# A change to a kernel

A Trainium2 kernel in raw Bass. Each change is traced through the code before it is run; then its result is given, and at the end why.

## The inputs

From the reference program:

~~~python
D_MODEL = 1024
BATCH = 1
SEQ = 512
DEPTH = 1
DEC_BATCH = 1
DEC_SEQ = 256
PAST_LEN = 128
SSM_EXPAND = 2
D_INNER = SSM_EXPAND * D_MODEL
SSM_HEAD_DIM = 64
SSM_HEADS = D_INNER // SSM_HEAD_DIM
SSM_GROUPS = 8
HEADS_PER_GROUP = SSM_HEADS // SSM_GROUPS
D_STATE = 128
CONV_K = 5
CHUNK = 128
CONV_CH = D_INNER + 2 * SSM_GROUPS * D_STATE
DT_MIN = 1e-3
DT_MAX = 1e-1
POOL_WIDTH = D_MODEL
POOL_WINDOWS = (2, 4, 8, 16)
POOL_GROUPS = len(POOL_WINDOWS)
POOL_GROUP_DIM = POOL_WIDTH // POOL_GROUPS
N_EXPERTS = 16
CAPACITY_FACTOR = 2
EXPERT_FF = 2816
EPS = 1e-6
IN_COLS = D_INNER + CONV_CH + 2 * SSM_HEADS + POOL_WIDTH + 2 * D_MODEL
kernel_name = "hybrid_ssd_pool_ec_encoder"
~~~

The reference program's inputs, by name, type and shape:

~~~text
x_prompt: float32 [1, 512, 1024]
x_sample: float32 [1, 256, 1024]
norm_mix_w: float32 [1, 1024]
w_in: float32 [1, 1024, 9280]
conv_w: float32 [1, 5, 4096]
conv_b: float32 [1, 4096]
dt_bias_f: float32 [1, 32]
dt_bias_b: float32 [1, 32]
a_log_f: float32 [1, 32]
a_log_b: float32 [1, 32]
d_skip: float32 [1, 32]
ssm_norm_w: float32 [1, 2048]
w_ssm_out: float32 [1, 2048, 1024]
w_pool: float32 [1, 4, 256, 256]
pool_scale: float32 [1, 1024]
w_o: float32 [1, 1024, 1024]
norm_ffn_w: float32 [1, 1024]
w_router: float32 [1, 1024, 16]
w_gate: float32 [1, 16, 1024, 2816]
w_up: float32 [1, 16, 1024, 2816]
w_down: float32 [1, 16, 2816, 1024]
norm_final_w: float32 [1024]
~~~

## The kernel

This version passes the check below. Parts that the changes do not touch are left out, as marked.

~~~python
from contextlib import ExitStack
import concourse.bass as bass
from concourse import mybir
F32 = mybir.dt.float32
F32R = mybir.dt.float32r
I32 = mybir.dt.int32
U32 = mybir.dt.uint32
ALU = mybir.AluOpType
ACT = mybir.ActivationFunctionType
AX_X = mybir.AxisListType.X
P = 128
D = 1024
KD = D // P
SEQS = (512, 256)
T = sum(SEQS)
NT = T // P
NTP = SEQS[0] // P
G = 8
H = 4
HD = 64
GW = H * HD
NH = 2 * G * H
TAPS = 5
CONV_IN = 2 + SEQS[0] + 4 + SEQS[1] + 2
CONV_OUT = CONV_IN - (TAPS - 1)
NQ = 4
WINDOWS = (2, 4, 8, 16)
# ... lines 28 to 35 left out
E = 16
# ... lines 37 to 39 left out
FT = 2816 // P
UNITS = (2,) * 11
NU = len(UNITS)
RAW = 3
UT = max(UNITS)
TURN_AT = 5
UW = UT * P * (2 * KD + KD)
EPS = 1e-6
ACUM, DT, DTDE, DS, DC = range(5)
LOG_TERMS = 9
DEC = 3
STATE_STEPS = ((0, 3), (1, 2), (2, 1), (4, 5))
STATE_FROM = (None, 0, 1, None)
# ... lines 53 to 58 left out
def three(a_hi, a_lo, b_hi, b_lo):
    return (a_hi, b_hi), (a_hi, b_lo), (a_lo, b_hi)
def per_head(ap):
    return ap.unsqueeze(2).to_broadcast([P, H, HD])
class Steps:
    def __init__(self, eng, sem, base=0):
        self.eng, self.sem, self.base, self.n = eng, sem, base, 0
    def __call__(self, ins):
        ins.then_inc(self.sem, 1)
        self.n += 1
        self.eng.wait_ge(self.sem, self.base + self.n)
class Alloc:
    def __init__(self, nc, ctx, held=None, cleared=()):
        self.nc, self.ctx, self.held, self.cleared = nc, ctx, held or ctx, list(cleared)
    def sb(self, name, shape, dt=F32):
        return self.ctx.enter_context(self.nc.sbuf_tensor(name, shape, dt))
    def ps(self, name, shape):
        return self.ctx.enter_context(self.nc.psum_tensor(name, shape, F32))
    def sem(self, name):
        return self.cleared.pop() if self.cleared else self.held.enter_context(self.nc.semaphore(name))
    def sems(self, *names):
        return [self.sem(n) for n in names]
def load_unit(sp, A, raw, s_raw, e, u):
# ... lines 82 to 85 left out
    sp.dma_start(raw[:, slot, 0:w], src).then_inc(s_raw[slot], 16)
def mixer(nc, block, signals, A, cst, acs, ys, us, gx, h2, xa, prob, idx, held, e_raw, s_eraw):
    with ExitStack() as ctx:
        a = Alloc(nc, ctx, signals)
        ident, tri_f, tri_b, ones, neg_half = cst
        h_hi, h_lo, edge, pscale, nw, fo, raw, wx_hi, wx_lo = held
        with ExitStack() as scan:
            b = Alloc(nc, scan)
            room = b.sb("room", [P, 4 * 2 * POOL_IN])
            wz_hi, wz_lo = (b.sb(n, [P, 2, KD * P], F32R) for n in ("wz_hi", "wz_lo"))
            head_tab = b.sb("head_tab", [P, G, 5, NT, 2 * H])
            conv_tab = b.sb("conv_tab", [P, G, 4 * (TAPS + 1)])
            skip_tab = b.sb("skip_tab", [P, G, H])
            with ExitStack() as first:
# ... lines 100 to 105 stand in the diff
                rstd_x = e.sb("rstd_x", [P, NT])
                bias = e.sb("bias", [P, NH])
                alog = e.sb("alog", [P, NH])
                ea = e.sb("ea", [P, NH])
                v, r, ex, z, q, p, dt, dA, acum, tot = (e.sb(f"h_{n}", [P, NT, NH])
                                                        for n in ("v", "r", "e", "z", "q", "p", "dt", "dA", "acum", "tot"))
# ... lines 112 to 160 left out
        pad = room[:, 0:2 * CONV_IN].rearrange("p (s n) -> p s n", s=2)
# ... lines 162 to 169 left out
        pp = [a.ps(f"pp{i}", [P, 1024]) for i in range(2)]
        ptr_bank, pdg_bank = (a.ps(n, [P, 512]) for n in ("ptr", "pdg"))
        off_banks = a.ps("off_banks", [P, 1024])
# ... lines 173 to 176 left out
        p_bc = off_banks[:, 0:T]
        p_dt, p_f, p_b, p_tot = (t[:, 0:NT * NH].rearrange("p (c n) -> p c n", c=NT)
# ... lines 179 to 190 left out
        m_par, s_ysp, s_wh, s_wl = a.sems("m_par", "s_ysp", "s_wh", "s_wl")
        s_raw = a.sems("s_raw0", "s_raw1")
        m_up = a.sems("m_up0", "m_up1")
        s_yld = a.sems(*[f"s_yld{g}" for g in range(G - 1)])
        s_gt = a.sems("s_gt0", "s_gt1")
        s_yh, s_yl, s_yl7, s_ga, s_gb, s_mg, s_mh, s_ml = a.sems(
            "s_yh", "s_yl", "s_yl7", "s_ga", "s_gb", "s_mg", "s_mh", "s_ml")
        s_bc = a.sems(*[f"s_bc{i}" for i in range(DEC)])
        s_zero, s_go, s_cpar, s_fe, s_head = a.sems("s_zero", "s_go", "s_cpar", "s_fe", "s_head")
        m_fo = a.sems("m_fo0", "m_fo1")
        s_upz, s_win, s_edge, s_pool, s_ph, s_pl = a.sems(
            "s_upz", "s_win", "s_edge", "s_pool", "s_ph", "s_pl")
        s_proj, s_pad, s_tap0, s_tap, s_conv, s_tanh, s_u = a.sems("s_proj", "s_pad", "s_tap0", "s_tap", "s_conv", "s_tanh", "s_u")
        s_zt, s_zs = a.sems("s_zt", "s_zs")
        s_tr, s_xb, s_cbm, s_ct, s_xw = a.sems("s_tr", "s_xb", "s_cbm", "s_ct", "s_xw")
        s_ust, s_stm, s_st = a.sems("s_ust", "s_stm", "s_st")
        s_rel, s_seg, s_exp, s_wf, s_wb, s_m, s_y = a.sems("s_rel", "s_seg", "s_exp", "s_wf", "s_wb", "s_m", "s_y")
        s_ycs, s_yc, s_yz = a.sems("s_ycs", "s_yc", "s_yz")
        s_sq, s_rs, s_yn, s_yt, s_yte = a.sems("s_sq", "s_rs", "s_yn", "s_yt", "s_yte")
        s_wo = [None, None, *a.sems(*[f"r_wo{k}" for k in range(2, KD)])]
        s_x, s_xa, s_h2 = (a.sems(f"{n}0", f"{n}1") for n in ("r_x", "r_xa", "r_h2"))
        m_c, m_n, m_pr, m_pr2, s_woh, s_wol, s_wrn, s_init = a.sems(
            "r_c", "r_n", "r_pr", "r_pr2", "r_woh", "r_wol", "r_wrn", "r_init")
        s_o, s_x2, s_sq2, s_rs2, s_h, s_t, s_ht, s_l, s_mx, s_nb, s_e, s_den, s_pr = a.sems(
# ... lines 215 to 228 stand in the diff
            return t.rearrange("p c (g d h) -> p c g d h", g=G, d=2)[:, :, :, d, :]
        def is0(g):
            return g == 0
        def weight(g, m):
            if m < 2:
                return m if g == 0 else 8 * g - 2 + m
            return 8 * g + m if g == 0 else 8 * g + m - 2
# ... lines 236 to 239 left out
        def projected(g, j):
            base = 0 if g == 0 else 8 * g - 2
            return base + j + (1 if j < 4 or g == 0 else 3)
# ... lines 243 to 253 left out
        def unit_done(n):
# ... lines 255 to 262 left out
            return (projected(g, 2 + m) if m < 2 else projected(g, 5) if m < 4
                    else filled(2 * (g - 1) + m - 4) if m < 6 else projected(g + 1, m - 6))
        def before(n):
            g, m = divmod(n, 8)
            if n < 8 * G - 2 and (m in (2, 3) if g else m in (4, 5)):
                return unit_done(n - 8) if g > 1 else projected(0, 5) if g else None
# ... lines 269 to 283 left out
            return 4 * P if ssm_weight(0) > n >= 8 * G - 2 and not isinstance(LAST[n - (8 * G - 2)], int) else KD * P
        OUTPUTS = last_outputs("p0") + 2
        def unit(n, half):
            return ((wz_hi, wz_lo) if parted(n) else (wx_hi, wx_lo))[half][:, n % 2, 0:width(n)]
        def probs_of(lo, hi):
# ... lines 289 to 306 stand in the diff
                sp.dma_start(raw[:, n % 2, 0:width(n)], src).then_inc(s_raw[n % 2], 16)
# ... lines 308 to 314 stand in the diff
                load(weight(g, 1), A["w_x"][g, 1])
                for m in range(2, 6):
                    load(weight(g, m), A["w_x"][g, m])
                load_fill(2 * g - 2)
                load_fill(2 * g - 1)
            for x in LAST:
                if isinstance(x, int):
                    load_fill(x)
                else:
                    load(pool_weight(int(x[1])), A["w_p"][int(x[1])])
            for n in range(2 * KD):
                load(ssm_weight(n), A["w_s"][n])
            for k in range(2):
                load(ssm_weight(2 * KD + k), A["w_o"][k])
# ... lines 329 to 335 left out
            sp.wait_ge(s_proj, summed(2 * KD - 1))
# ... lines 337 to 341 left out
            sp.dma_start(nffn[:], A["norm_ffn"].partition_broadcast(P)).then_inc(m_n, 16)
# ... lines 343 to 359 left out
        def _(pool):
            def load_bc(gs, c):
                if not (is0(gs) and c < DEC):
                    pool.wait_ge(s_y, 6 * gs + (c - DEC + 1))
                elif c == 0:
                    pool.wait_ge(m_acs, 32)
# ... lines 366 to 368 left out
            def ssd(gs):
# ... lines 370 to 372 left out
                pool.sem_inc(s_go, 1)
                for lo, hi in ((0, NTP), (NTP, NT)):
                    col = chunk_col(lo)
                    ins = pool.tensor_copy(ct[:, lo:hi, :].rearrange("p c n -> p (c n)"),
                                           u[:, 3, col:col + (hi - lo) * P])
                ins.then_inc(s_ct, 1)
# ... lines 379 to 400 left out
            def group_rstd(gs):
                pool.wait_ge(s_sq, 6 * gs + NT)
                pool.sem_inc(s_go, 1)
                rs = Steps(pool, s_rs, 2 * gs)
                rs(pool.tensor_scalar(ssq[:], ssq[:], 1.0 / GW, EPS, ALU.mult, ALU.add))
# ... lines 406 to 412 left out
            def load_up(n):
                q = POOL_ORDER[n]
                if n >= 2:
                    pool.wait_ge(s_pool, n - 1)
                for lo, hi, at in ((0, SEQS[0], POOL_AT[0]), (SEQS[0], T, POOL_AT[1])):
                    pool.dma_start(up[n % 2][:, :, at:at + hi - lo],
                                   us[2 * q:2 * q + 2, :, lo:hi].rearrange("i p t -> p i t")).then_inc(m_up[n % 2], 16)
# ... lines 420 to 425 stand in the diff
            row(pool.tensor_scalar(ssq_x[:], ssq_x[:], 1.0 / D, EPS, ALU.mult, ALU.add))
            pool.wait_ge(s_neg, 1)
            row(pool.tensor_tensor(rstd_x[:], ssq_x[:], neg_half[:], ALU.pow))
            for c in range(DEC):
                load_bc(0, c)
# ... lines 431 to 437 left out
            pool.sem_inc(s_go, 1)
# ... lines 439 to 450 left out
            pool.sem_inc(s_go, 1)
# ... lines 452 to 463 left out
            pool.sem_inc(s_go, 1)
# ... lines 465 to 467 left out
            pool.sem_inc(s_go, 1)
            pool.tensor_tensor(wr[:], wr[:], nffn_c[:].unsqueeze(2).to_broadcast([P, KD, E]), ALU.mult).then_inc(s_wrn, 1)
            pool.wait_ge(s_proj, summed(2 * KD - 1))
            pool.sem_inc(s_go, 1)
            for sem in prepared:
                pool.sem_clear(sem)
# ... lines 474 to 480 left out
        def _(act):
            def high(n):
                act.wait_ge(s_raw[n % 2], 16 * (n // 2 + 1))
                if before(n):
                    act.wait_ge(s_proj, before(n))
                act.activation(unit(n, 0), raw[:, n % 2, 0:width(n)], ACT.Copy).then_inc(s_wh, 1)
            def fill_out(k):
                n = fo_index(k)
                act.wait_ge(s_proj, filled(k))
# ... lines 490 to 507 left out
            def pool_out(q, i):
# ... lines 509 to 511 left out
                act.activation(out_buf[out_slot(n)], pp[n % 2][:, 0:T], ACT.Copy,
                               scale=pscale[:, 2 * q + i:2 * q + i + 1]).then_inc(s_fe, 1)
# ... lines 514 to 519 left out
            def to_pad(g, j):
                act.wait_ge(s_proj, projected(g, j))
                if not (is0(g) and j < 2):
                    act.wait_ge(s_conv, 4 * g + (j - 1))
                act.activation(pad[:, j % 2, 2:2 + SEQS[0]], pp[j % 2][:, 0:SEQS[0]], ACT.Copy)
                act.activation(pad[:, j % 2, 6 + SEQS[0]:6 + T], pp[j % 2][:, SEQS[0]:T], ACT.Copy)\
                   .then_inc(s_pad, 1)
            def first_tap(g, j):
                w0 = j * (TAPS + 1)
                if j == 0 and not is0(g):
                    act.wait_ge(s_tr, 6 * g)
                    act.wait_ge(s_ct, g)
                act.wait_ge(s_pad, 4 * g + (j + 1))
                act.activation(u[:, j, :], pad[:, j % 2, 0:CONV_OUT], ACT.Identity,
                               scale=conv_tab[:, g, w0:w0 + 1], bias=conv_tab[:, g, w0 + TAPS:w0 + TAPS + 1])\
                   .then_inc(s_tap0, 1)
            def tanh_conv(g, j):
                act.wait_ge(s_conv, 4 * g + (j + 1))
                if not (is0(g) and j < 2):
                    act.wait_ge(s_u, 4 * g + (j - 1))
                act.activation(th[:, j % 2, :], u[:, j, :], ACT.Tanh).then_inc(s_tanh, 1)
            def tanh_z(g, j):
                lo, hi = (0, NTP) if j == 4 else (NTP, NT)
                act.wait_ge(s_proj, projected(g, j))
                if not is0(g):
                    act.wait_ge(s_yz, 6 * g + (hi - NT))
                act.activation(zs[:, lo:hi, :].rearrange("p c w -> p (c w)"), pp[j % 2][:, 0:(hi - lo) * GW],
                               ACT.Tanh, scale=0.5).then_inc(s_zt, 1)
# ... lines 548 to 555 left out
            def span(gs, c):
                act.wait_ge(s_bc[c % DEC], 16 * NT // DEC * gs + 16 * (c // DEC + 1))
                act.wait_ge(s_head, 1)
                for h in range(H):
                    ins = act.activation(dec[:, c % DEC, 0, h, :], dec[:, c % DEC, 0, h, :], ACT.Relu,
                                         scale=-1.0, bias=head_tab[:, gs, ACUM, c, h:h + 1])
# ... lines 562 to 581 left out
            def y_high(g):
# ... lines 583 to 585 left out
                for i in range(2):
                    act.activation(y_hi[g][:, i, :], y_lo[g][:, i, :].bitcast(F32), ACT.Copy,
                                   scale=nw[:, 2 * g + i:2 * g + i + 1]).then_inc(s_yh, 1)
            def y_high_turned(c):
                g = G - 1
                act.wait_ge(s_yt, 6 * g + (c + 1))
                for i in range(2):
                    ins = act.activation(y_hi[g][:, i, c * P:(c + 1) * P], pyt7[c % 2][:, i * P:(i + 1) * P], ACT.Copy,
# ... lines 594 to 768 left out
            def wo_high(k):
                act.wait_ge(s_wo[k], 16)
                act.activation(wo_hi[k], wo_raw[k], ACT.Copy).then_inc(s_woh, 1)
# ... lines 772 to 776 left out
            def row_turned(t):
# ... lines 778 to 780 left out
                act.activation(hhT[:, t % 2].rearrange("p k n -> p (k n)"), p_t[:], ACT.Copy).then_inc(s_ht, 1)
            def softmax_exp(t):
                act.wait_ge(s_nb, 1 if t < NTP else 2)
                act.activation(prob[:, t, :], p_l[:, t * E:(t + 1) * E], ACT.Exp, bias=mxl[:, t:t + 1],
                               scale=rstd_r[:, t:t + 1], accum_out=den[:, t:t + 1]).then_inc(s_e, 1)
            def sums_out(lo, hi):
                for d, sign in enumerate((1.0, -1.0)):
                    rows_d = slice(d * G * H, (d + 1) * G * H)
# ... lines 789 to 846 stand in the diff
                both(g, g - 1, g - 2 if g > 1 else None)
            last(G - 1, G - 2)
            for t in range(NTP):
                row_square(t)
                row_turned(t)
# ... lines 852 to 862 left out
        def _(pe):
            def channels(g, j, part):
                if part == 0:
                    if j >= 2:
                        pe.wait_ge(s_pad, 4 * g + (j - 1))
                    elif not is0(g):
                        pe.wait_ge(s_zs, 2 * g + (j - 1))
                    pe.wait_ge(s_wl, weight(g, j) + 1)
                rows(j, weight(g, j), part)
            def rows(slot, n, part):
                n0, n1 = (SEQS[0], T) if part == 2 else (0, SEQS[0])
# ... lines 874 to 877 left out
                if part == 2:
                    mm.then_inc(s_proj, 1)
            def fill(k, part):
                if part == 0:
                    if k < EARLY:
                        pe.wait_ge(s_pad, 4 * (k // 2 + 1) + 3 + k % 2)
# ... lines 884 to 887 left out
                    pe.wait_ge(s_wl, fill_weight(k) + 1)
                rows(k if k < EARLY else EARLY + last_outputs(k), fill_weight(k), part)
            def pool_map(n, i):
# ... lines 891 to 893 left out
                pe.wait_ge(s_wl, pool_weight(q) + 1)
# ... lines 895 to 901 left out
                mm.then_inc(s_proj, 1)
            def gate_rows(g, c):
                j, part = (4, c) if c < NTP else (5, c - NTP)
                if part == 0:
                    if is0(g):
                        pe.wait_ge(s_pad, j - 1)
                    else:
                        pe.wait_ge(s_fe, 2 * (g - 1) + j - 3)
                    pe.wait_ge(s_wl, weight(g, 5) + 1)
                for k in range(KD):
                    cols = slice(k % (KD // 2) * GW, (k % (KD // 2) + 1) * GW)
                    for i, (h, w) in enumerate(three(h_hi, h_lo, wz_hi, wz_lo)):
                        mm = pe.matmul(pp[j % 2][:, part * GW:(part + 1) * GW],
                                       h[:, k, c * P:(c + 1) * P], w[:, k // (KD // 2), cols],
                                       start=(k == 0 and i == 0), stop=(k == KD - 1 and i == 2))
                if c in (NTP - 1, NT - 1):
                    mm.then_inc(s_proj, 1)
# ... lines 919 to 961 left out
            def turn_y(gy, c):
# ... lines 963 to 969 left out
                to = pyt7[c % 2] if gy == G - 1 else pyt
                for i in range(2):
                    mm = pe.transpose(to[:, i * P:(i + 1) * P], y[:, c, i * P:(i + 1) * P], ident[:])
                mm.then_inc(s_yt, 1)
            def both(g, gs, gy):
# ... lines 975 to 981 stand in the diff
                states(gs, 0)
                channels(g, 2, 1)
                states(gs, 1)
                channels(g, 2, 2)
                states(gs, 2)
                channels(g, 3, 0)
                states(gs, 3)
                channels(g, 3, 1)
                output(gs, 0)
                channels(g, 3, 2)
# ... lines 992 to 1000 left out
                gate_rows(g, 0)
                output(gs, 4)
                gate_rows(g, 1)
                gate_rows(g, 2)
# ... lines 1005 to 1065 left out
            def keep_warm(n, to):
                for _ in range(n):
                    pe.matmul(to, ident[:], ident[:], start=True, stop=True)
            def rows_out(t, k0, k1):
                if k0 == 0:
                    pe.wait_ge(*((s_ga, KD - 1 + t) if t < 2 else (s_x2, t - 1)))
                for k in range(k0, k1):
                    pe.wait_ge(s_ml, k + 1)
                    pe.wait_ge(*((s_wl, ssm_weight(2 * KD + k) + 1) if k < 2 else (s_wol, k - 1)))
# ... lines 1075 to 1095 left out
            def residual():
# ... lines 1097 to 1119 left out
                for b in range(NTP):
                    mm = pe.transpose(p_s[0:E, b * P:(b + 1) * P], prob[:, b, :], ident[:])
# ... lines 1122 to 1131 left out
                pe.wait_ge(s_picks, 1)
                pe.transpose(p_s[0:CAPS[0], 256:256 + E], picks[0:E, :], ident[0:E, 0:E])
                pe.wait_ge(s_pb, 1)
                for b in range(NT - NTP):
                    mm = pe.transpose(p_s[0:ROWS, b * P:(b + 1) * P], pblk[:, b, :], ident[:])
                mm.then_inc(s_pt, 1)
# ... lines 1138 to 1172 stand in the diff
                    mm = pe.matmul(t[:, c, :], w[:], dA[:, c, :], start=True, stop=True)
            mm.then_inc(s_cum, 1)
            for c in range(NTP):
                for d, w in enumerate((tri_f, tri_b)):
# ... lines 1177 to 1191 stand in the diff
            last(G - 1, G - 2)
            residual()
        @block.vector
        def _(dve):
            def low(n):
                dve.wait_ge(s_wh, n + 1)
                dve.tensor_tensor(unit(n, 1), raw[:, n % 2, 0:width(n)], unit(n, 0).bitcast(F32), ALU.subtract)\
                   .then_inc(s_wl, 1)
            sums = Steps(dve, s_win)
            def pool_sum(n, s):
# ... lines 1202 to 1211 left out
                sums(dve.tensor_tensor(dst[:, :, 0:length], src[:, :, 0:length], src[:, :, shift:shift + length],
                                       ALU.add))
            def pool_in(n):
# ... lines 1215 to 1219 left out
                for at, length in zip(POOL_AT, SEQS):
                    left = src[:, :, at - half:at]
                    ins = dve.tensor_tensor(left, left, edge[:, q, 0:half].unsqueeze(1).to_broadcast([P, 2, half]),
                                            ALU.mult)
                    if half > 1:
                        right = src[:, :, at + length - 2 * half + 1:at + length - half]
                        ins = dve.tensor_tensor(right, right,
                                                edge[:, q, half:w - 1].unsqueeze(1).to_broadcast([P, 2, half - 1]),
                                                ALU.mult)
                ins.then_inc(s_edge, 1)
                dve.wait_ge(s_edge, n + 1)
                for at, lo, length in zip(POOL_AT, (0, SEQS[0]), SEQS):
                    ins = dve.scalar_tensor_tensor(out=pooled[1 - q % 2][:, :, lo:lo + length],
                                                   in0=src[:, :, at - half:at - half + length], scalar=1.0 / w,
                                                   in1=src_in[:, :, at:at + length], op0=ALU.mult, op1=ALU.subtract)
                ins.then_inc(s_pool, 1)
# ... lines 1236 to 1239 left out
            def conv(g, j, k0=1, k1=TAPS):
                w0 = j * (TAPS + 1)
                for k in range(k0, k1):
                    if k == 1:
                        dve.wait_ge(s_tap0, 4 * g + (j + 1))
                    else:
                        dve.wait_ge(s_tap, (TAPS - 2) * (4 * g + j) + k - 1)
                    ins = dve.scalar_tensor_tensor(out=u[:, j, :], in0=pad[:, j % 2, k:k + CONV_OUT],
                                                   scalar=conv_tab[:, g, w0 + k:w0 + k + 1], in1=u[:, j, :],
                                                   op0=ALU.mult, op1=ALU.add)
                    ins.then_inc(s_tap if k < TAPS - 1 else s_conv, 1)
            def silu(g, j):
                dve.wait_ge(s_tanh, 4 * g + (j + 1))
                dve.wait_ge(s_conv, 4 * g + (j + 1))
                dve.scalar_tensor_tensor(out=u[:, j, :], in0=th[:, j % 2, :], scalar=1.0, in1=u[:, j, :],
                                         op0=ALU.add, op1=ALU.mult).then_inc(s_u, 1)
            def gate(g, j):
                lo, hi = (0, NTP) if j == 4 else (NTP, NT)
                dve.wait_ge(s_zt, 2 * g + (j - 3))
                flat = zs[:, lo:hi, :].rearrange("p c w -> p (c w)")
                dve.scalar_tensor_tensor(out=flat, in0=flat, scalar=1.0, in1=pp[j % 2][:, 0:(hi - lo) * GW],
                                         op0=ALU.add, op1=ALU.mult).then_inc(s_zs, 1)
# ... lines 1262 to 1267 left out
            def y_low_turned(c):
                g = G - 1
                dve.wait_ge(s_yte, 6 * g + (c + 1))
                for i in range(2):
                    ins = dve.scalar_tensor_tensor(out=y_lo[g][:, i, c * P:(c + 1) * P], in0=pyt7[c % 2][:, i * P:(i + 1) * P],
# ... lines 1273 to 1304 left out
            def weighted(gs, c):
                dve.wait_ge(s_wf, 6 * gs + (c + 1))
                for h in range(H):
                    ins = dve.scalar_tensor_tensor(out=mat[:, c, h, :], in0=cbm[:, c, 1, :],
# ... lines 1309 to 1311 left out
            def spans(gs, c):
                dve.wait_ge(s_rel, 6 * gs + (c + 1))
                for h in range(H):
                    ins = dve.scalar_tensor_tensor(out=dec[:, c % DEC, 0, h, :], in0=dec[:, c % DEC, 1, h, :],
# ... lines 1316 to 1322 left out
            def carry(gs, k):
# ... lines 1324 to 1330 left out
                for d, c in enumerate(STATE_STEPS[k]):
                    ins = dve.tensor_tensor(heads(stt[:, d, :]), heads(st[:, STATE_FROM[k], d, :]),
# ... lines 1333 to 1337 left out
            def combine(gs, c, ycs):
# ... lines 1339 to 1341 left out
                for d in dirs:
                    ins = dve.tensor_tensor(heads(off[:, d, :]), heads(poff[:, d, :]),
# ... lines 1344 to 1518 left out
            def add(t):
# ... lines 1520 to 1536 left out
            def softmax(part, between=None):
                lo, hi = (0, NTP) if part == 0 else (NTP, NT)
# ... lines 1539 to 1546 left out
                dve.wait_ge(s_e, hi)
                dve.reciprocal(den[:, lo:hi], den[:, lo:hi]).then_inc(s_den, 1)
                dve.wait_ge(s_den, part + 1)
                if part:
                    dve.tensor_tensor(pblk[:, :, 32:ROWS], prob[:, lo:hi, :],
                                      den[:, lo:hi].unsqueeze(2).to_broadcast([P, hi - lo, E]), ALU.mult).then_inc(s_pb, 1)
                dve.tensor_tensor(prob[:, lo:hi, :], prob[:, lo:hi, :],
                                  den[:, lo:hi].unsqueeze(2).to_broadcast([P, hi - lo, E]), ALU.mult).then_inc(s_pr, 1)
# ... lines 1555 to 1557 left out
            def values(part):
                r, n, _ = chosen(part)
# ... lines 1560 to 1563 left out
            def top(part, i):
                r, n, _ = chosen(part)
                ch(dve.max(tops[r, 8 * i:8 * i + 8], (left if i else pt)[r, 0:n]))
            def found(part, i):
                r, n, _ = chosen(part)
                ch(dve.max_index(place[r, 8 * i:8 * i + 8], tops[r, 8 * i:8 * i + 8], (left if i else pt)[r, 0:n]))
            def dropped(part, i):
                r, n, _ = chosen(part)
# ... lines 1572 to 1577 left out
            def numbered(part):
                r, _, cap = chosen(part)
                dve.tensor_scalar(picks[r, 0:cap], place[r, 0:cap], float(part * SEQS[0]), None, ALU.add).then_inc(s_picks, 1)
            def residual():
# ... lines 1582 to 1585 left out
                add(2)
                norm(2)
                add(3)
# ... lines 1589 to 1592 left out
                add(4)
# ... lines 1594 to 1598 left out
                add(5)
# ... lines 1600 to 1603 left out
                numbered(0)
                softmax(1, lambda: norm(5))
                values(1)
                for i in range(CAPS[1] // 8):
                    best(1, i)
                numbered(1)
# ... lines 1610 to 1640 stand in the diff
            chain(dve.tensor_scalar(z[:], ex[:], 2.0, None, ALU.add))
            chain(dve.reciprocal(p[:], z[:]))
            chain(dve.tensor_tensor(z[:], ex[:], p[:], ALU.mult))
            chain(dve.tensor_tensor(q[:], z[:], z[:], ALU.mult))
            chain(dve.tensor_scalar(p[:], q[:], 1.0 / (2 * LOG_TERMS - 1), None, ALU.mult))
            for k in range(LOG_TERMS - 2, 0, -1):
                chain(dve.scalar_tensor_tensor(out=p[:], in0=p[:], scalar=1.0 / (2 * k + 1), in1=q[:],
                                               op0=ALU.add, op1=ALU.mult))
            chain(dve.scalar_tensor_tensor(out=p[:], in0=p[:], scalar=1.0, in1=z[:], op0=ALU.add, op1=ALU.mult))
            chain(dve.scalar_tensor_tensor(out=dt[:], in0=p[:], scalar=2.0, in1=r[:], op0=ALU.mult, op1=ALU.add))
            dve.scalar_tensor_tensor(out=dA[:], in0=dt[:], scalar=-1.0,
                                     in1=ea[:].unsqueeze(1).to_broadcast([P, NT, NH]),
                                     op0=ALU.mult, op1=ALU.mult).then_inc(s_dA, 1)
            dve.wait_ge(s_dA, 1)
# ... lines 1655 to 1672 stand in the diff
            dve.tensor_copy(head_tab[:, :, DTDE], by_group(p[:]))
            dve.wait_ge(s_act, 5)
# ... lines 1675 to 1683 stand in the diff
            for g in range(1, G):
                both(g, g - 1)
            last(G - 1)
            residual()
        return prepared, (*((sem, 16 * NT // 2) for sem in (*s_xa, *s_h2)), (s_idx, 1), (m_pr, 16), (m_pr2, 16))
def experts(nc, block, signals, cleared, mixed, A, cst, raw, s_raw, h2, xa, idx, outs):
    with ExitStack() as ctx:
        a = Alloc(nc, ctx, signals, cleared)
        ident, neg_half = cst[0], cst[4]
# ... lines 1693 to 1715 left out
        s_wh, s_wl, s_gu, s_dn, s_hid, s_t, s_hl, s_xl, s_ye, s_free = a.sems(
            "e_wh", "e_wl", "e_gu", "e_dn", "e_hid", "e_t", "e_hl", "e_xl", "e_ye", "e_free")
        s_tg, s_sg, s_hh, s_ig, s_is, s_g, s_xt, s_xh, s_sc, s_aff = a.sems(
            "e_tg", "e_sg", "e_hh", "e_ig", "e_is", "e_g", "e_xt", "e_xh", "e_sc", "e_aff")
        s_go = a.sem("e_go")
        f_x = a.sems(*[f"f_x{t}" for t in range(NT)])
        f_n, f_io, f_off, f_g, f_y, f_row, f_rsq, f_fin, f_sq, f_rs, f_o, f_out, f_put = a.sems(
# ... lines 1723 to 1735 left out
        def listed(engine):
            for sem, count in mixed:
                engine.wait_ge(sem, count)
        def stored(engine):
            for sem, count in mixed[:4]:
                engine.wait_ge(sem, count)
        @block.sync
        def _(sp):
            def load(e, u):
                n = NU * e + u
                sp.wait_ge(s_wh, 3 * n + 3)
                sp.wait_ge(s_wl, 3 * n + 3)
                load_unit(sp, A, raw, s_raw, e, u)
# ... lines 1749 to 1770 left out
        def _(pool):
# ... lines 1772 to 1823 left out
        def _(act):
            def high(e, u, k):
                n = NU * e + u
                if k == 0:
                    act.wait_ge(s_raw[n % RAW], 16 * (n // RAW + 1))
                    act.wait_ge(s_gu, n + 1)
                if k == 2:
                    act.wait_ge(s_dn, n + 1)
                lo, hi, at = pieces(UNITS[u])[k]
                act.activation(wh[:, n % 2, at:at + hi - lo], raw[:, n % RAW, lo:hi], ACT.Copy).then_inc(s_wh, 1)
# ... lines 1834 to 1906 left out
            def low(e, u, k):
                n = NU * e + u
                lo, hi, at = pieces(UNITS[u])[k]
                to = slice(at, at + hi - lo)
                dve.wait_ge(s_wh, 3 * n + (W0 + k + 1))
                dve.tensor_tensor(wl[:, n % 2, to], raw[:, n % RAW, lo:hi], wh[:, n % 2, to].bitcast(F32),
                                  ALU.subtract).then_inc(s_wl, 1)
# ... lines 1914 to 2095 left out
        cst = [a.sb(n, [P, P]) for n in ("ident", "tri_f", "tri_b", "ones")] + [a.sb("neg_half", [P, NT])]
# ... lines 2097 to 2100 left out
            h_hi, h_lo = (f.sb(n, [P, KD, T], F32R) for n in ("h_hi", "h_lo"))
            edge = f.sb("edge", [P, NQ, WINDOWS[-1]])
            pscale = f.sb("pscale", [P, KD])
            nw = f.sb("nw", [P, 2 * G])
            fo = f.sb("fo", [P, T])
            w_raw = f.sb("w_raw", [P, 2, KD * P])
            wx_hi, wx_lo = (f.sb(n, [P, 2, KD * P], F32R) for n in ("wx_hi", "wx_lo"))
            held = (h_hi, h_lo, edge, pscale, nw, fo, w_raw, wx_hi, wx_lo)
            held_size = 4 * (2 * KD * T + NQ * WINDOWS[-1] + KD + 2 * G + T + 6 * KD * P)
        raw = a.sb("raw", [P, RAW, UW])
        s_raw = a.sems(*[f"e_raw{i}" for i in range(RAW)])
# ... lines 2112 to 2139 left out
    conv_tab = np.concatenate([cx, cb, cc], axis=2).transpose(3, 1, 2, 0).reshape(P, G, -1)
    nw = w["ssm_norm_w"][0].reshape(G, 2, P).transpose(2, 0, 1)
    skip = np.broadcast_to(w["d_skip"][0].reshape(1, G, H), (P, G, H))
    gate = w["w_gate"][0].reshape(E, KD, P, FT, P)
# ... lines 2144 to 2156 left out
    edge = np.ones((NQ, WINDOWS[-1]), np.float32)
# ... lines 2158 to 2191 left out
    A = {k[3:]: nc.dram_tensor(k, v.shape, _mybir.dt.from_np(v.dtype), kind="ExternalInput").ap()
         for k, v in arrays.items()}
# ... lines 2194 to 2197 left out
~~~

## The check

Each version is built for the chip and then run in the instruction-level simulator with its race detector on. The run must end, and the outputs must be finite and agree with the reference within bounds. A version can fail by a data race, a semaphore race, a deadlock, NaN or inf, wrong values, a read of memory that it has not written, or a refusal by the build. The simulator fills memory that was never written with NaN and refuses most reads of bytes that still belong to an earlier tile. The race detector takes semaphore waits and drains, with what follows from them, as order. Queue order serves between TensorE's matmuls and transposes, except in the row-tile case below; on another engine it does not order a compute instruction's write after an earlier compute instruction's read, whatever the distance. It also counts as data races, when nothing orders them, two engines on one PSUM bank and 32-partition quadrant, reads included; two matmuls from different row tiles of one tiling mode into one bank and quadrant; and two Pool instructions in which different Q7 cores both read or both write the same 16 partitions, the cores being counted from each operand's start partition. A wait on an engine's compute instruction covers its earlier compute instructions. Most reads of SBUF or PSUM bytes last written under another tensor's name are refused, padding included.

## Change 1, to the kernel above

~~~diff
--- before.py
+++ after.py
@@ -100,6 +100,8 @@
                 e = Alloc(nc, first)
                 x_rows = e.sb("x_rows", [P, NT, D])
                 hT = e.sb("hT", [P, KD, T])
+                rb = e.sb("rb", [P, T])
+                hn = x_rows[:].rearrange("p c d -> p (c d)").rearrange("p (k t) -> p k t", k=KD)
                 wdt = e.sb("wdt", [P, KD, NH])
                 nmix = e.sb("nmix", [P, KD])
                 ssq_x = e.sb("ssq_x", [P, NT])
@@ -215,14 +217,17 @@
             "r_o", "r_x2", "r_sq", "r_rs", "r_h", "r_t", "r_ht", "r_l", "r_mx", "r_nb", "r_e", "r_den", "r_prob")
         s_pb, s_pt, s_cp, s_ch, s_picks, s_ia, s_idx = a.sems("c_pb", "c_pt", "c_cp", "c_ch", "c_picks", "c_ia", "c_idx")
         m_x = a.sems(*[f"m_x{c}" for c in range(NT)])
-        m_small, m_const, m_acs = a.sems("m_small", "m_const", "m_acs")
+        m_small, m_const, m_acs, m_ident, m_nmix, s_wdn, s_rb = a.sems(
+            "m_small", "m_const", "m_acs", "m_ident", "m_nmix", "s_wdn", "s_rb")
         m_xT = a.sems(*[f"m_xT{k}" for k in range(KD)])
         s_ssq, s_rstd, s_rows, s_hT = a.sems("s_ssq", "s_rstd", "s_rows", "s_hT")
         s_dt, s_dve, s_act, s_cum, s_cumT, s_copy = a.sems("s_dt", "s_dve", "s_act", "s_cum", "s_cumT", "s_copy")
         s_hh, s_hl = a.sems("s_hh", "s_hl")
         s_neg, s_absv, s_ones, s_dA, s_de = a.sems("s_neg", "s_absv", "s_ones", "s_dA", "s_de")
-        prepared = (*m_x, *m_xT, m_small, s_ssq, s_rstd, s_rows, s_hT, s_dt, s_dve, s_act, s_cum, s_cumT, s_copy,
+        prepared = (*m_x, *m_xT, m_small, m_const, m_ident, m_nmix, s_wdn, s_rb, s_ssq, s_rstd, s_rows, s_hT, s_dt, s_dve, s_act, s_cum, s_cumT, s_copy,
                     s_hh, s_hl, s_neg, s_absv, s_ones, s_dA, s_de, m_par, s_head, s_zero, s_cpar)
+        parts = ((0, SEQS[0]), (SEQS[0], T))
+        shares = (*((0, *part) for part in parts), *((k, 0, T) for k in range(1, KD)))
         def by_group(t):
             return t.rearrange("p c (g x) -> p g c x", g=G)
         def by_dir(t, d):
@@ -289,18 +294,21 @@
             return h2[lo * P:hi * P, D:D + E].rearrange("(c p) e -> p c e", p=P)
         @block.sync
         def _(sp):
-            for c in range(NT):
+            def load_xT(k):
+                sp.dma_start(hT[:, k], A["xT"][k]).then_inc(m_xT[k], 16)
+            def load_x(c):
                 sp.dma_start(x_rows[:, c], A["x"][c]).then_inc(m_x[c], 16)
-            for k in range(KD):
-                if 1 <= k <= 2:
-                    sp.dma_start(raw[:, k - 1], A["w_x"][0, k - 1]).then_inc(s_raw[k - 1], 16)
-                sp.dma_start(hT[:, k], A["xT"][k]).then_inc(m_xT[k], 16)
+            load_xT(0)
+            for m in range(2):
+                sp.dma_start(raw[:, m], A["w_x"][0, m]).then_inc(s_raw[m], 16)
+            load_xT(1)
+            load_xT(2)
+            sp.dma_start(ident[:], A["ident"]).then_inc(m_ident, 16)
+            for c in range(NT - 1):
+                load_x(c)
+                load_xT(c + 3)
+            load_x(NT - 1)
             sp.dma_start(wdt[:], A["w_dt"]).then_inc(m_small, 16)
-            sp.dma_start(conv_tab[:], A["conv_tab"]).then_inc(m_par, 16)
-            sp.dma_start(skip_tab[:], A["d_skip"]).then_inc(m_par, 16)
-            sp.dma_start(pscale[:], A["pool_scale"]).then_inc(m_par, 16)
-            sp.dma_start(nw[:], A["ssm_norm"]).then_inc(m_par, 16)
-            sp.dma_start(edge[:].rearrange("p q n -> p (q n)"), A["edge"].partition_broadcast(P)).then_inc(m_par, 16)
             def load(n, src):
                 if n >= 2:
                     sp.wait_ge(s_wl, n - 1)
@@ -308,7 +316,18 @@
             def load_fill(k):
                 q, i = (POOL_ORDER[k // 2], k % 2) if k < 8 else ((k - 8) // 4, (2, 4, 3, 5)[(k - 8) % 4])
                 load(fill_weight(k), A["w_g"][q, i])
-            for m in range(2, 6):
+            for m in range(2, 4):
+                load(weight(0, m), A["w_x"][0, m])
+            sp.dma_start(conv_tab[:], A["conv_tab"]).then_inc(m_par, 16)
+            sp.dma_start(pscale[:], A["pool_scale"]).then_inc(m_par, 16)
+            sp.dma_start(nw[:], A["ssm_norm"]).then_inc(m_par, 16)
+            sp.dma_start(bias[:], A["dt_bias"].partition_broadcast(P)).then_inc(m_const, 16)
+            sp.dma_start(alog[:], A["a_log"].partition_broadcast(P)).then_inc(m_const, 16)
+            sp.dma_start(tri_f[:], A["tri_f"]).then_inc(m_const, 16)
+            sp.dma_start(tri_b[:], A["tri_b"]).then_inc(m_const, 16)
+            sp.dma_start(skip_tab[:], A["d_skip"]).then_inc(m_par, 16)
+            sp.dma_start(edge[:].rearrange("p q n -> p (q n)"), A["edge"].partition_broadcast(P)).then_inc(m_par, 16)
+            for m in range(4, 6):
                 load(weight(0, m), A["w_x"][0, m])
             for g in range(1, G):
                 load(weight(g, 0), A["w_x"][g, 0])
@@ -420,6 +439,10 @@
             pool.memset(ones[:], 1.0).then_inc(s_ones, 1)
             pool.memset(neg_half[:], -0.5).then_inc(s_neg, 1)
             pool.memset(pad, 0.0).then_inc(s_zero, 1)
+            pool.wait_ge(m_nmix, 16)
+            pool.wait_ge(m_small, 16)
+            pool.sem_inc(s_go, 1)
+            pool.tensor_tensor(wdt[:], wdt[:], nmix[:].unsqueeze(2).to_broadcast([P, KD, NH]), ALU.mult).then_inc(s_wdn, 1)
             pool.wait_ge(s_ssq, NT)
             pool.sem_inc(s_go, 1)
             row = Steps(pool, s_rstd)
@@ -789,58 +812,65 @@
                     ins = act.activation(acT[rows_d, lo:hi].rearrange("r c l -> r (c l)"), p_T[rows_d, 0:(hi - lo) * P],
                                          ACT.Copy, scale=sign)
                 ins.then_inc(s_copy, 1)
-            act.dma_start(ident[:], A["ident"]).then_inc(m_const, 16)
-            act.dma_start(tri_f[:], A["tri_f"]).then_inc(m_const, 16)
-            act.dma_start(tri_b[:], A["tri_b"]).then_inc(m_const, 16)
-            act.dma_start(nmix[:], A["norm_mix"]).then_inc(m_const, 16)
-            act.dma_start(bias[:], A["dt_bias"].partition_broadcast(P)).then_inc(m_const, 16)
-            act.dma_start(alog[:], A["a_log"].partition_broadcast(P)).then_inc(m_const, 16)
-            for c in range(NT):
+            act.dma_start(nmix[:], A["norm_mix"]).then_inc(m_nmix, 16)
+            def first_high(k):
+                act.wait_ge(m_xT[k], 16)
+                act.activation(h_hi[:, k, :], hT[:, k, :], ACT.Copy, scale=nmix[:, k:k + 1]).then_inc(s_hh, 1)
+            def input_square(c):
                 act.wait_ge(m_x[c], 16)
                 act.activation(x_rows[:, c, :], x_rows[:, c, :], ACT.Square, accum_out=ssq_x[:, c:c + 1]).then_inc(s_ssq, 1)
-            act.wait_ge(m_const, 96)
-            act.activation(ea[:], alog[:], ACT.Exp).then_inc(s_act, 1)
+            act.wait_ge(m_nmix, 16)
+            first_high(0)
             high(weight(0, 0))
             high(weight(0, 1))
-            for k in range(KD):
-                act.wait_ge(s_hT, k + 1)
-                act.activation(h_hi[:, k, :], hT[:, k, :], ACT.Copy).then_inc(s_hh, 1)
-            act.wait_ge(s_zero, 1)
+            first_high(1)
+            first_high(2)
+            for c in range(NT - 1):
+                input_square(c)
+                first_high(c + 3)
+            input_square(NT - 1)
+            act.wait_ge(s_proj, projected(0, 1))
+            for i, (lo, hi) in enumerate(parts):
+                act.wait_ge(s_rows, i + 1)
+                act.activation(rb[:, lo:hi], p_bc[:, lo:hi], ACT.Copy).then_inc(s_rb, 1)
+            for i, (k, lo, hi) in enumerate(shares):
+                act.wait_ge(s_hT, i + 1)
+                act.activation(h_hi[:, k, lo:hi], hn[:, k, lo:hi], ACT.Copy).then_inc(s_hh, 1)
+                if i in (1, 2):
+                    high(weight(0, i + 1))
+            act.wait_ge(m_const, 64)
+            act.activation(ea[:], alog[:], ACT.Exp).then_inc(s_act, 1)
             act.wait_ge(s_cpar, 2)
-            to_pad(0, 0)
             first_tap(0, 0)
-            high(weight(0, 2))
-            to_pad(0, 1)
             first_tap(0, 1)
-            high(weight(0, 3))
-            tanh_conv(0, 0)
-            act.wait_ge(s_absv, 1)
-            act.activation(ex[:], ex[:], ACT.Exp).then_inc(s_act, 1)
             high(weight(0, 4))
-            tanh_conv(0, 1)
             high(weight(0, 5))
             to_pad(0, 2)
             first_tap(0, 2)
+            tanh_conv(0, 0)
+            to_pad(0, 3)
+            first_tap(0, 3)
+            act.wait_ge(s_absv, 1)
+            act.activation(ex[:], ex[:], ACT.Exp).then_inc(s_act, 1)
+            tanh_conv(0, 1)
+            tanh_z(0, 4)
+            high(weight(1, 0))
+            tanh_z(0, 5)
             act.wait_ge(s_cumT, 1)
             sums_out(0, NTP)
-            tanh_conv(0, 2)
-            act.wait_ge(s_de, 1)
-            act.activation(v[:], v[:], ACT.Exp).then_inc(s_act, 1)
-            act.activation(z[:], acum[:], ACT.Exp).then_inc(s_act, 1)
-            act.activation(q[:], tot[:], ACT.Exp).then_inc(s_act, 1)
             act.wait_ge(s_cumT, 2)
             sums_out(NTP, NT)
             act.wait_ge(s_copy, 2)
             for d in range(2):
                 act.dma_start(acs.rearrange("(g d h) t -> d g h t", g=G, d=2)[d],
                               acT[d * G * H:(d + 1) * G * H].rearrange("r c l -> r (c l)")).then_inc(m_acs, 16)
-            to_pad(0, 3)
-            first_tap(0, 3)
+            tanh_conv(0, 2)
+            act.wait_ge(s_de, 1)
+            act.activation(v[:], v[:], ACT.Exp).then_inc(s_act, 1)
+            act.activation(z[:], acum[:], ACT.Exp).then_inc(s_act, 1)
+            act.activation(q[:], tot[:], ACT.Exp).then_inc(s_act, 1)
             tanh_conv(0, 3)
-            high(weight(1, 0))
             high(weight(1, 1))
-            tanh_z(0, 4)
-            tanh_z(0, 5)
             act.wait_ge(s_cpar, 3)
             act.wait_ge(m_acs, 32)
             for g in range(1, G):
@@ -975,7 +1005,8 @@
                 f = 2 * (g - 1)
                 for c in range(NT):
                     turn(gs, c)
-                    channels(g, c // 3, c % 3)
+                    if g > 1 or c >= 3:
+                        channels(g, c // 3, c % 3)
                     if gy is not None:
                         turn_y(gy, c)
                 channels(g, 2, 0)
@@ -1138,35 +1169,43 @@
                 pe.wait_ge(s_picks, 2)
                 pe.matmul(p_s[CAPS[0]:SLOTS, 256:256 + E], picks[32:ROWS, 0:CAPS[1]], ident[32:ROWS, 32:ROWS],
                           start=True, stop=True).then_inc(s_ia, 1)
-            pe.wait_ge(m_const, 96)
-            keep_warm(8, pp[0][:, 0:P])
+            def pair(j0, lo, hi, k, waits):
+                for j in (j0, j0 + 1):
+                    if k == 0 and lo == 0:
+                        for sem, count in waits(j):
+                            pe.wait_ge(sem, count)
+                    for n0, n1 in parts:
+                        if lo <= n0 and n1 <= hi:
+                            for i, (w, h) in enumerate(three(wx_hi, wx_lo, h_hi, h_lo)):
+                                mm = pe.matmul(pp[j % 2][:, n0:n1], w[:, j % 2, k * P:(k + 1) * P], h[:, k, n0:n1],
+                                               start=(k == 0 and i == 0), stop=(k == KD - 1 and i == 2))
+                    if k == KD - 1:
+                        mm.then_inc(s_proj, 1)
             pe.wait_ge(s_ones, 1)
-            pe.wait_ge(s_rstd, 2)
-            for c in range(NT):
-                mm = pe.matmul(p_bc[:, c * P:(c + 1) * P], rstd_x[:, c:c + 1].to_broadcast([P, P]), ident[:],
-                               start=True, stop=True)
-            mm.then_inc(s_rows, 1)
-            keep_warm(24, pp[0][:, 0:P])
-            pe.wait_ge(s_wl, weight(0, 1) + 1)
+            for _ in range(36):
+                pe.matmul(pp[0][:, 0:P], ones[:], ones[:], start=True, stop=True)
             for k in range(KD):
                 pe.wait_ge(s_hl, k + 1)
-                for j in range(2):
-                    for n0, n1 in ((0, SEQS[0]), (SEQS[0], T)):
-                        for i, (w, h) in enumerate(three(wx_hi, wx_lo, h_hi, h_lo)):
-                            mm = pe.matmul(pp[j][:, n0:n1], w[:, j, k * P:(k + 1) * P], h[:, k, n0:n1],
-                                           start=(k == 0 and i == 0), stop=(k == KD - 1 and i == 2))
-                    if k == KD - 1:
-                        mm.then_inc(s_proj, 1)
-            pe.wait_ge(m_small, 16)
+                pair(0, 0, T, k, lambda j: ((s_wl, weight(0, j) + 1),))
+            pe.wait_ge(m_ident, 16)
+            pe.wait_ge(s_rstd, 2)
+            for lo, hi in parts:
+                for c in range(lo // P, hi // P):
+                    mm = pe.matmul(p_bc[:, c * P:(c + 1) * P], rstd_x[:, c:c + 1].to_broadcast([P, P]), ident[:],
+                                   start=True, stop=True)
+                mm.then_inc(s_rows, 1)
+            pe.wait_ge(s_wdn, 1)
             for c in range(NT):
                 for k in range(KD):
                     mm = pe.matmul(p_dt[:, c, :], hT[:, k, c * P:(c + 1) * P], wdt[:, k, :],
                                    start=(k == 0), stop=(k == KD - 1))
             mm.then_inc(s_dt, 1)
-            for part in range(3):
-                channels(0, 2, part)
-            channels(0, 3, 0)
-            channels(0, 3, 1)
+            for i, (k, lo, hi) in enumerate(shares):
+                pe.wait_ge(s_hl, KD + i + 1)
+                pair(2, lo, hi, k, lambda j: ((s_pad, j - 1), (s_wl, weight(0, j) + 1)))
+            for c in range(NT):
+                gate_rows(0, c)
+            pe.wait_ge(m_const, 64)
             pe.wait_ge(s_dA, 3)
             for c in range(NT):
                 for t, w in ((p_f, tri_f), (p_b, tri_b), (p_tot, ones)):
@@ -1177,15 +1216,15 @@
                     mm = pe.matmul(p_T[d * G * H:(d + 1) * G * H, c * P:(c + 1) * P], dAd[:, d, c, :], w[:],
                                    start=True, stop=True)
             mm.then_inc(s_cumT, 1)
-            channels(0, 3, 2)
+            channels(1, 0, 0)
             pe.wait_ge(s_copy, 1)
             for c in range(NTP, NT):
                 for d, w in enumerate((tri_f, tri_b)):
                     mm = pe.matmul(p_T[d * G * H:(d + 1) * G * H, (c - NTP) * P:(c - NTP + 1) * P], dAd[:, d, c, :],
                                    w[:], start=True, stop=True)
             mm.then_inc(s_cumT, 1)
-            for c in range(NT):
-                gate_rows(0, c)
+            channels(1, 0, 1)
+            channels(1, 0, 2)
             pe.wait_ge(s_copy, 2)
             for g in range(1, G):
                 both(g, g - 1, g - 2 if g > 1 else None)
@@ -1610,31 +1649,60 @@
                 dve.wait_ge(s_ia, 1)
                 dve.tensor_copy(idx[:], p_s[0:SLOTS, 256:256 + E]).then_inc(s_idx, 1)
                 dve.wait_ge(s_idx, 1)
-            dve.wait_ge(m_const, 96)
+            def first_low(k):
+                dve.wait_ge(s_hh, k + 1)
+                dve.scalar_tensor_tensor(out=h_lo[:, k, :], in0=hT[:, k, :], scalar=nmix[:, k:k + 1],
+                                         in1=h_hi[:, k, :].bitcast(F32), op0=ALU.mult, op1=ALU.subtract).then_inc(s_hl, 1)
+            def scaled_to_pad(j):
+                dve.wait_ge(s_proj, projected(0, j))
+                dve.wait_ge(s_zero, 1)
+                dve.wait_ge(s_rb, 2)
+                dve.tensor_tensor(pad[:, j, 2:2 + SEQS[0]], pp[j][:, 0:SEQS[0]], rb[:, 0:SEQS[0]], ALU.mult)
+                dve.tensor_tensor(pad[:, j, 6 + SEQS[0]:6 + T], pp[j][:, SEQS[0]:T], rb[:, SEQS[0]:T], ALU.mult)\
+                   .then_inc(s_pad, 1)
+            dve.wait_ge(m_nmix, 16)
+            first_low(0)
             low(weight(0, 0))
             low(weight(0, 1))
-            dve.wait_ge(s_rows, 1)
-            for k in range(KD + 1):
-                if k < KD:
-                    dve.wait_ge(m_xT[k], 16)
-                    dve.scalar_tensor_tensor(out=hT[:, k, :], in0=hT[:, k, :], scalar=nmix[:, k:k + 1],
-                                             in1=p_bc, op0=ALU.mult, op1=ALU.mult).then_inc(s_hT, 1)
-                if k:
-                    dve.wait_ge(s_hh, k)
-                    dve.tensor_tensor(h_lo[:, k - 1, :], hT[:, k - 1, :], h_hi[:, k - 1, :].bitcast(F32), ALU.subtract)\
+            for k in range(1, KD):
+                first_low(k)
+            dve.wait_ge(s_ssq, NT)
+            for i in range(len(shares) + 1):
+                if i < len(shares):
+                    k, lo, hi = shares[i]
+                    if k == 0:
+                        dve.wait_ge(s_rb, i + 1)
+                    dve.scalar_tensor_tensor(out=hn[:, k, lo:hi], in0=hT[:, k, lo:hi], scalar=nmix[:, k:k + 1],
+                                             in1=rb[:, lo:hi], op0=ALU.mult, op1=ALU.mult).then_inc(s_hT, 1)
+                if i == 1:
+                    scaled_to_pad(0)
+                if i == 3:
+                    scaled_to_pad(1)
+                if i:
+                    k, lo, hi = shares[i - 1]
+                    dve.wait_ge(s_hh, KD + i)
+                    dve.tensor_tensor(h_lo[:, k, lo:hi], hn[:, k, lo:hi], h_hi[:, k, lo:hi].bitcast(F32), ALU.subtract)\
                        .then_inc(s_hl, 1)
+                if i in (2, 3):
+                    low(weight(0, i))
             dve.wait_ge(m_par, 80)
             dve.tensor_scalar(pscale[:], pscale[:], 0.5, None, ALU.mult).then_inc(s_cpar, 1)
             dve.tensor_scalar(conv_tab[:], conv_tab[:], 0.5, None, ALU.mult).then_inc(s_cpar, 1)
             dve.tensor_scalar(nw[:], nw[:], 0.5, None, ALU.mult).then_inc(s_cpar, 1)
             dve.wait_ge(s_cpar, 3)
-            low(weight(0, 2))
-            low(weight(0, 3))
             conv(0, 0)
+            low(weight(0, 4))
+            low(weight(0, 5))
+            conv(0, 1)
             dve.wait_ge(s_dt, 1)
+            dve.wait_ge(m_const, 64)
             chain = Steps(dve, s_dve)
-            chain(dve.tensor_tensor(v[:], p_dt, bias[:].unsqueeze(1).to_broadcast([P, NT, NH]), ALU.add))
-            dve.scalar_tensor_tensor(out=ex[:], in0=v[:], scalar=-1.0, in1=v[:], op0=ALU.mult, op1=ALU.min)               .then_inc(s_absv, 1)
+            for c in range(NT):
+                ins = dve.scalar_tensor_tensor(out=v[:, c, :], in0=p_dt[:, c, :], scalar=rstd_x[:, c:c + 1], in1=bias[:],
+                                               op0=ALU.mult, op1=ALU.add)
+            chain(ins)
+            dve.scalar_tensor_tensor(out=ex[:], in0=v[:], scalar=-1.0, in1=v[:], op0=ALU.mult, op1=ALU.min)\
+               .then_inc(s_absv, 1)
             chain(dve.tensor_scalar(r[:], v[:], 0.0, None, ALU.max))
             silu(0, 0)
             dve.wait_ge(s_act, 2)
@@ -1655,18 +1723,17 @@
             for d in range(2):
                 dve.tensor_copy(dAd[:, d].rearrange("p c (g h) -> p c g h", g=G), by_dir(dA[:], d)).then_inc(s_dA, 1)
             dve.tensor_copy(head_tab[:, :, DT], by_group(dt[:]))
-            conv(0, 1)
-            low(weight(0, 4))
+            low(weight(1, 0))
+            gate(0, 4)
             silu(0, 1)
-            low(weight(0, 5))
             conv(0, 2)
-            silu(0, 2)
             dve.wait_ge(s_cum, 1)
             dve.tensor_copy(by_dir(acum[:], 0), by_dir(p_f, 0))
             dve.tensor_copy(by_dir(acum[:], 1), by_dir(p_b, 1))
             chain(dve.tensor_copy(tot[:], p_tot))
             dve.tensor_tensor(v[:], tot[:], acum[:], ALU.subtract).then_inc(s_de, 1)
             dve.tensor_copy(head_tab[:, :, ACUM], by_group(acum[:]))
+            silu(0, 2)
             conv(0, 3)
             dve.wait_ge(s_act, 3)
             chain(dve.tensor_tensor(p[:], v[:], dt[:], ALU.mult))
@@ -1675,9 +1742,7 @@
             dve.tensor_copy(head_tab[:, :, DS], by_group(z[:]))
             dve.tensor_copy(head_tab[:, :, DC], by_group(q[:])).then_inc(s_head, 1)
             silu(0, 3)
-            low(weight(1, 0))
             low(weight(1, 1))
-            gate(0, 4)
             gate(0, 5)
             dve.wait_ge(m_acs, 32)
             dve.wait_ge(s_head, 1)
~~~

### Trace

**Step 1. The diff in order.**
- Tensors: adds `rb` [P, 768] in the `first` scope. `hn` is a view of `x_rows` (6·1024 = 8·768 = 6144 columns).
- Semaphores: adds `m_ident`, `m_nmix`, `s_wdn`, `s_rb`. `prepared` gains these and `m_const`. `shares` has nine entries, with k=0 split at 512.
- SP: reorders input loads, takes over `ident`, `tri_f`, `tri_b`, `bias` and `alog`, and puts the parameter loads after weights 2 and 3.
- Pool: scales `wdt` by `nmix`.
- ACT: `first_high`, copies of `p_bc` to `rb`, second `h_hi` writes, reordered taps, tanh and exps.
- - PE: `pair`, later `p_bc`, gate rows before the cumulative sums, `channels(1, 0, *)` moved out of `both`.
- DVE: `first_low`, `hn`, `scaled_to_pad`, per-chunk `v`, reordered lows, convs and gates.

**Step 2. Input counts.** `m_const` receives bias, alog, tri_f and tri_b: 4·16 = 64, and ACT, PE and DVE wait for 64. `m_par` receives conv_tab, pscale, nw, skip_tab and edge: 80, as `dve.wait_ge(m_par, 80)` asks. `m_ident` and `m_nmix` have one DMA each. The xT loads are 0, 1, 2, then c+3 for c=0..4, so 3..7; x gets 0..5. ACT consumes in that same order. No count is short.

**Step 3. First projection.** `first_high(k)` waits `m_xT[k]` and raises `s_hh` to k+1. `first_low(k)` waits that, which also covers its read of `hT`; `nmix` is covered by `m_nmix`. PE waits `s_hl` k+1 and, at k=0, `s_wl` 1 and then 2. For each j the outputs are `pp[j][:, 0:512]` and `[512:768]`, in two banks, and each opens with `start` once. At k=7, j=0 brings `s_proj` to 1 and j=1 to 2, equal to `projected(0, 0)` and `projected(0, 1)`. The 36 warm matmuls precede this on the same queue and wait `s_ones`.

**Step 4. Can the second `h_hi` and `h_lo` writes overtake readers?** ACT waits `s_proj` 2 before any of them, so PE has read both halves. DVE's reads of `h_hi` in `first_low` precede through `s_hl`, then PE. DVE rewrites `h_lo` only after `s_hh` KD+i, raised by ACT after its `s_proj` wait. This chain orders every overwrite.

**Step 5. `hn` over the squares.** ACT squares `x_rows` in place; `dve.wait_ge(s_ssq, NT)` precedes the first `hn` write. All six squares are therefore complete. Shares 0, 1, 2, ..., 8 raise `s_hT` to 1, 2, 3, ..., 9. ACT waits i+1, raises `s_hh` to 9..17, DVE waits 8+i for share i−1, and PE waits `s_hl` 8+i+1. First, middle (i=4: 5, 13, 13) and last (9, 17, 17) agree.

**Step 6. `rb` and `p_bc`.** `p_bc` is `off_banks[:, 0:768]`; part 0 is one bank and part 1 the next. ACT copies part i after `s_rows` i+1, so PE may write the second bank meanwhile, in a different bank. DVE waits `s_rb` 1, then 2. PE reads `rstd_x` after `s_rstd` 2 and `ident` after `m_ident`.

The next PE writes are `p_dt`, with no wait on `s_rb`. If `p_dt` sat in `off_banks`, they could race ACT's read of `p_bc`. The tuple giving `p_dt` its bank is left out. The printed lines show no overlap, so this stays an unverified risk rather than a finding.

**Step 7. `scaled_to_pad` and the bank handover.** It waits `s_proj` 1 or 2, `s_zero` 1 and `s_rb` 2, then raises `s_pad` to 1 and 2. Does ACT's later increment of `s_pad` mix with DVE's? `to_pad(0, 2)` waits `s_proj` 3, and PE reached that only after `s_pad` 2. The values are ordered. `pair(2, ...)` writes `pp[0]` after `s_pad` 1 and `pp[1]` after 2, so DVE's PSUM reads are finished. Share (0,512,768) needs no new wait, as it follows on the queue. Share k=7 is whole, so `s_proj` goes to 3 and 4.

**Step 8. Circular wait around weights 2 and 3?** SP `load(2)` needs `s_wl` 1 and `load(3)` needs 2, both early. ACT does `high(2)` after share 1 and `high(3)` after share 2; DVE does `low(2)` at i=2 after share 1's subtraction, and `low(3)` at i=3. PE's first share needs `s_pad` 2 and `s_wl` 4, and DVE waits for no PE result past `s_proj` 2 to give them. ACT has already waited `s_proj` 2, so weights 0 and 1 are free to overwrite. No cycle forms.

**Step 9. The `dt` path.** `wdt` is scaled by Pool after `m_small` and `m_nmix`; PE waits `s_wdn`. `hT` is no longer modified and all its loads were covered by `s_hl` 8. DVE's `v` reads `rstd_x`, reached through `s_rstd`, PE and `s_dt`; `bias` is under `m_const`. The algebra, rstd·(x·(nmix·wdt)) + bias, equals the old one. Six writes precede `chain(ins)`, whose wait covers the earlier ones. Only one input is in PSUM.

**Step 10. ACT against DVE after the shares.** `conv(0,0)` follows `s_tap0` 1. `to_pad(0,2)` needs `s_conv` 1, and `to_pad(0,3)` needs 2, which DVE gives after `low(4)` and `low(5)`; ACT issued both highs beforehand. SP `load(4)` needs `s_wl` 3, already given. `s_absv` follows `s_dt`. `silu(0,0)` needs `s_tanh` 1, issued before ACT waits `s_absv`. `s_act` counts ea, ex, v, z, q as 1..5, matching the waits.

`silu(0,2)` needs ACT's `tanh_conv(0,2)`, which stands behind `s_cumT` 2; PE gets there after `s_zs` 1 and `s_wl` 7, both before that point on DVE. `gate(0,4)` needs `tanh_z(0,4)`, whose `s_proj` 5 comes from gate rows needing `s_pad` 3 and `s_wl` 6. All are earlier.

**Step 11. `channels(1, 0, *)`.** It waits `s_zs` 1, so `gate(0,4)` has released `pp[0]`, and `s_wl` 7, so weight 6 is ready. It brings `s_proj` to 7 = `projected(1, 0)`, after gate rows gave 5 and 6. `both(1, ...)` skips c=0..2 and starts with `channels(1, 1, 0)`; nothing is done twice. `high(6)` and `high(7)` overwrite weights 2 and 3 after ACT waited `s_proj` 3 and 4.

**Step 12. Clears, reuse and space.** Pool clears `prepared` only after `s_proj` reaches `summed(15)`; every new semaphore's full value was waited for long before. Late `first_tap` writes wait `s_cpar`, which follows all `hn` and `rb` reads by DVE, so memory sharing with a closed scope would also be ordered there. `rb` adds 3 KiB per partition; the total cannot be formed from printed lines.

**Step 13. Weighing.** No traced place leads to a failure. The riskiest new access is the overwrite of `h_hi`/`h_lo` with normalized rows, closed by `act.wait_ge(s_proj, projected(0, 1))`. The `hn` view is closed by `dve.wait_ge(s_ssq, NT)`. What remains is the unseen bank of `p_dt` and the unseen space total. The forecast is a pass.

Verdict before the run: it passes the check (chance of passing: 77 in 100).

### Result

The version passed the check. It also gave the right result on a Trainium2 chip.

## Why change 1 passed

A near version failed with a data race:

~~~text
PsumBankConflict: PSUM bank conflict (core 0): Activation READ(off_banks) and the earlier DVE READ(off_banks) both use PSUM bank 6, partitions 0-31, and nothing orders them: the earlier instruction is DVE instruction #11 and engine Activation is only synchronized with DVE instructions through #10.
[cut]
~~~

From that version to this one:

~~~diff
--- before.py
+++ after.py
@@ -831,8 +831,8 @@
             input_square(NT - 1)
             act.wait_ge(s_proj, projected(0, 1))
+            for i, (lo, hi) in enumerate(parts):
+                act.wait_ge(s_rows, i + 1)
+                act.activation(rb[:, lo:hi], p_bc[:, lo:hi], ACT.Copy).then_inc(s_rb, 1)
             for i, (k, lo, hi) in enumerate(shares):
-                if k == 0:
-                    act.wait_ge(s_rows, i + 1)
-                    act.activation(rb[:, lo:hi], p_bc[:, lo:hi], ACT.Copy).then_inc(s_rb, 1)
                 act.wait_ge(s_hT, i + 1)
                 act.activation(h_hi[:, k, lo:hi], hn[:, k, lo:hi], ACT.Copy).then_inc(s_hh, 1)
@@ -1672,7 +1672,7 @@
                     k, lo, hi = shares[i]
                     if k == 0:
-                        dve.wait_ge(s_rows, i + 1)
+                        dve.wait_ge(s_rb, i + 1)
                     dve.scalar_tensor_tensor(out=hn[:, k, lo:hi], in0=hT[:, k, lo:hi], scalar=nmix[:, k:k + 1],
-                                             in1=p_bc[:, lo:hi], op0=ALU.mult, op1=ALU.mult).then_inc(s_hT, 1)
+                                             in1=rb[:, lo:hi], op0=ALU.mult, op1=ALU.mult).then_inc(s_hT, 1)
                 if i == 1:
                     scaled_to_pad(0)
~~~

The easiest place to break was the hand-off of `p_bc`, a view of `off_banks`. ACT and DVE both want the broadcast row scales, and the check counts two engines on one PSUM bank and quadrant as a race, reads included; the PSUM skill page reports the collision on trn2 for read against read too. Here only ACT reads `p_bc`, in `act.activation(rb[:, lo:hi], p_bc[:, lo:hi], ACT.Copy).then_inc(s_rb, 1)`. DVE multiplies by `rb` in SBUF, after `dve.wait_ge(s_rb, i + 1)` for the two k=0 shares, and `scaled_to_pad` waits `s_rb` 2.

In the near version ACT's copy of part 0 and the first share's `in1=p_bc[:, lo:hi]` on DVE both waited for `s_rows`, and neither waited for the other. The message names an ACT read and an earlier DVE read of `off_banks`, bank 6. ACT is synchronized through DVE #10. Two lows plus eight `first_low` make ten DVE instructions, which ACT gets through PE and `s_proj`. If #11 counts from one, it is likely the first `hn` share. Bank 6 is likely part 0: `pp` takes four banks, `ptr` and `pdg` one each.

At i=1 the share's own `dve.wait_ge(s_rb, i + 1)` already asks for `s_rb` 2, so `scaled_to_pad(0)` finds it given; copying both parts before the share loop keeps that wait from standing behind ACT's first `h_hi` share.

The trace in hindsight. The forecast was right. Step 6 decided it: it recorded that DVE waits `s_rb` 1, then 2, but tested `p_bc` only for PE writing against ACT reading, not for DVE and ACT reading one bank. Step 13 ranked the `h_hi`/`h_lo` overwrite as riskiest, so the near version's hazard was closed only implicitly.

One clause of step 8 is false: DVE does wait for a PE result past `s_proj` 2, since `s_rb` 2 rests on `s_rows` 2, which PE gives after the first projection. PE gives it before the first `pair(2, ...)`, so the step's conclusion that no cycle forms still holds.

Steps 6 and 12 left the bank of `p_dt` and the space total open on left-out lines, and step 12's remark on memory sharing is conditional on an unprinted layout. The simulator pass settles that the build fits and that its race detector finds no conflict over `p_dt`; the correct chip result is evidence for that run only.

To carry over. When a change stages a PSUM row through SBUF for another engine, check that every later reader uses the copy and waits for the copy's semaphore; two unordered reads of one bank and quadrant by different engines already conflict.
